# A change to a kernel

A Trainium2 kernel in raw Bass. Each change is traced through the code before it is run; then its result is given, and at the end why.

## The inputs

From the reference program:

~~~python
D_MODEL = 1024
BATCH = 1
SEQ = 256
DEPTH = 1
DEC_BATCH = 1
DEC_SEQ = 64
PAST_LEN = 256
CHUNK = 64
EPS = 1e-6
GDN_HEADS = 4
GDN_DK = 128
GDN_DV = 128
CONV_W = 4
GDN_QK = GDN_HEADS * GDN_DK
GDN_VW = GDN_HEADS * GDN_DV
CONV_DIM = 2 * GDN_QK + GDN_VW
MLA_HEADS = 4
Q_RANK = 384
KV_RANK = 256
NOPE_DIM = 128
ROPE_DIM = 64
V_DIM = 128
QK_DIM = NOPE_DIM + ROPE_DIM
ROPE_THETA = 10000.0
Q_BLOCK = 128
MIX_WIDTH = GDN_VW + MLA_HEADS * V_DIM
IN_WIDTH = CONV_DIM + GDN_VW + 2 * GDN_HEADS + Q_RANK + KV_RANK + ROPE_DIM
N_MEM = 256
MEM_HEADS = 4
MEM_HEAD_DIM = 128
N_EXPERTS = 32
TOP_K = 4
D_FF = D_MODEL
SWIGLU_ALPHA = 1.702
SWIGLU_LIMIT = 7.0
MOE_BLOCK = 128
kernel_name = 'hybrid_gdn_mla_memxattn_moe_stream_step'
F32 = jnp.float32
~~~

The reference program's inputs, by name, type and shape:

~~~text
x_prompt: float32 [1, 256, 1024]
x_sample: float32 [1, 64, 1024]
cache_kv_latent: float32 [1, 1, 256, 256]
cache_k_rope: float32 [1, 1, 256, 64]
state_gdn: float32 [1, 1, 4, 128, 128]
state_conv: float32 [1, 1, 3, 1536]
cache_mem_k: float32 [1, 1, 256, 4, 128]
cache_mem_v: float32 [1, 1, 256, 4, 128]
mem_prompt: float32 [1, 256, 1024]
norm_mix: float32 [1, 1024]
w_in: float32 [1, 1024, 2760]
conv_w: float32 [1, 4, 1536]
a_log: float32 [1, 4]
dt_bias: float32 [1, 4]
gdn_norm: float32 [1, 128]
q_a_norm: float32 [1, 384]
w_qb: float32 [1, 384, 768]
kv_a_norm: float32 [1, 256]
w_kvb: float32 [1, 256, 1024]
q_norm: float32 [1, 192]
k_nope_norm: float32 [1, 128]
k_rope_norm: float32 [1, 64]
w_out: float32 [1, 1024, 1024]
norm_mem: float32 [1, 1024]
mem_norm: float32 [1, 1024]
w_mq: float32 [1, 1024, 512]
w_mk: float32 [1, 1024, 512]
w_mv: float32 [1, 1024, 512]
mq_norm: float32 [1, 128]
mk_norm: float32 [1, 128]
w_mo: float32 [1, 512, 1024]
norm_ffn: float32 [1, 1024]
w_router: float32 [1, 1024, 32]
b_router: float32 [1, 32]
w_gu: float32 [1, 32, 1024, 2048]
b_gu: float32 [1, 32, 2048]
w_down: float32 [1, 32, 1024, 1024]
b_down: float32 [1, 32, 1024]
~~~

## The kernel

This version passes the check below. Parts that the changes do not touch are left out, as marked.

~~~python
from contextlib import ExitStack
import numpy as np
import concourse.bass as bass
from concourse import mybir
F32 = mybir.dt.float32
BF16 = mybir.dt.bfloat16
I32 = mybir.dt.int32
ALU = mybir.AluOpType
ACT = mybir.ActivationFunctionType
AX = mybir.AxisListType.X
P = 128
D = 1024
KD = D // P
SEQ, DEC, PAST = 256, 64, 256
T = SEQ + DEC
TB = (T + P - 1) // P
CH = 64
NC = T // CH
CONV_DIM, CW = 1536, 4
NU, NZ = CONV_DIM // P, 4
H, HD = 4, 128
Q_RANK, KV_RANK, ROPE = 384, 256, 64
QK = HD + ROPE
IN_W = 2760
AB0 = (NU + NZ) * P
CL0 = AB0 + 2 * H
CLW = Q_RANK + KV_RANK + ROPE
NKEY = SEQ + PAST + DEC
NMEM = 256
E, TOPK, FF = 32, 4, 1024
SLOTS = 64
EPS = 1e-6
ALPHA, LIMIT = 1.702, 7.0
NEG = -1e30
BIG = 3e38
XTRA = T // SLOTS - 1
LIST = 32
LEVELS = (1, 2, 4, 8, 16, 32)
C_ID, C_ONE, C_US, C_U, C_LV, C_IO, C_COS, C_SIN, C_AM, C_E3, C_TH, C_EV, C_MH = (
    0, 128, 256, 384, 448, 832, 1152, 1248, 1344, 1472, 1504, 1508, 1513)
C_N = 1520
# ... lines 42 to 53 left out
    half = ROPE // 2
# ... lines 55 to 66 left out
def trunk_kernel(nc, x_prompt, x_sample, cache_kv_latent, cache_k_rope, state_gdn, state_conv, cache_mem_k,
# ... lines 68 to 72 left out
    with ctx:
        def sb(name, cols, dt=F32, parts=P):
            return ctx.enter_context(nc.sbuf_tensor(name, [parts, cols], dt))
        sems = {}
        def sem(name):
            if name not in sems:
                sems[name] = ctx.enter_context(nc.semaphore(name))
            return sems[name]
        ONCE = {
# ... lines 82 to 89 left out
        def mark(name):
            return sem(next(engine for engine in ONCE if name in ONCE[engine]) + "_events")
        def at(name):
            engine = next(engine for engine in ONCE if name in ONCE[engine])
            return sem(engine + "_events"), ONCE[engine].index(name) + 1
        NORM = {"mem": 0, "x": KD, "x2n": 2 * KD, "x3n": 3 * KD}
        ATT = {"mla": 0, "mem": H * TB}
        RES = {"x2": (0, 0), "x3": (2 * TB, TB)}
        W = sb("weights", 24576)
        V = sb("stream", 8192)
        R = sb("small_weights", 4352)
        X = sb("x", TB * D)
        XS = sb("scaled", TB * D)
        HM = sb("hT", KD * T)
        KV = sb("mem_kv", 4096)
        CO = sb("const", C_N)
        GN = sb("gain_rows", 768)
        GC = sb("gain_cols", 64)
        SM = sb("stats", 480)
        PS = [ctx.enter_context(nc.psum_tensor(f"bank{i}", [P, 512], F32)) for i in range(8)]
# ... lines 110 to 129 left out
        UW = SEQ + DEC + 2 * (CW - 1)
# ... lines 131 to 138 left out
        x3 = X[:, :].rearrange("p (b d) -> p b d", b=TB)
        xs3 = XS[:, :].rearrange("p (b d) -> p b d", b=TB)
# ... lines 141 to 152 left out
        NP_ = NC * H
# ... lines 154 to 158 left out
        MT = W[0:CH, 7680:8960].rearrange("p (n i) -> p n i", n=NP_)
        KQ = W[0:CH, 8960:10240].rearrange("p (n i) -> p n i", n=NP_)
# ... lines 161 to 203 left out
        wmq_sb = W[:, 16384:20480].rearrange("p (k n) -> p k n", k=KD)
        wmo_sb = W[:, 20480:24576].rearrange("p (k n) -> p k n", k=4)
        gu_sb = W[:, 0:16384].rearrange("p (k n) -> p k n", k=KD)
        dn_sb = W[:, 16384:24576].rearrange("p (k n) -> p k n", k=KD)
        xparts = V[:, 0:4608].bitcast(BF16).rearrange("p (b s d) -> p b s d", b=TB, s=3)
        yacc = V[:, 4608:7168].rearrange("p (j n) -> p j n", j=NC)
        b3 = V[0:96, 7168:8192].bitcast(BF16)
        braw = V[0:96, 0:2048]
        bhi = V[0:96, 2048:3072].bitcast(BF16)
        bmid = V[0:96, 3072:4096].bitcast(BF16)
        bdn = V[0:E, 4608:5632]
        wr_sb = V[:, 5632:5888].rearrange("p (k n) -> p k n", k=KD)
        gateT = V[0:E, 5888:6272]
        bd = R[:, 0:640].rearrange("p (j t) -> p j t", j=NC)
        xgT = R[:, 640:1152].rearrange("p (k t) -> p k t", k=KD)
        gt_sb, sig_sb, up_sb = R[:, 1152:1664], R[:, 1664:2176], R[:, 2176:2688]
        act_sb = R[:, 2688:3200]
        actT = R[:, 3200:3712].rearrange("p (k t) -> p k t", k=4)
        y_sb = R[:, 3712:4224]
        sel = R[0:96, 4224:4256].bitcast(BF16)
        gcur = R[:, 4256:4261]
        gate = KV[:, 0:96].rearrange("p (b e) -> p b e", b=TB)
        gated = KV[:, 96:256].rearrange("p (j e) -> p j e", j=NC)
        rpos = KV[:, 256:355].rearrange("p (b e) -> p b e", b=TB)
        mask = KV[:, 356:452].rearrange("p (b e) -> p b e", b=TB)
        lg = KV[:, 452:560].rearrange("p (b e) -> p b e", b=TB)
        mrep = KV[:, 560:668].rearrange("p (b e) -> p b e", b=TB)
        top8 = KV[:, 668:692].rearrange("p (b e) -> p b e", b=TB)
        rep8 = KV[:, 692:716].rearrange("p (b e) -> p b e", b=TB)
        S = KV[:, 716:908].bitcast(BF16).rearrange("p (b a s) -> p b a s", b=TB, a=2)
        id3 = KV[0:96, 908:925].bitcast(BF16)
# ... lines 235 to 241 left out
        def bank(i, parts=P, **kw):
            return PS[i][0:parts, :]
        def view(i, pattern, parts=P, cols=512, dt=None, **kw):
            a = PS[i][0:parts, 0:cols]
            return a.rearrange(pattern, **kw)
        def bcast(ap, shape, *axes):
            for a in axes:
                ap = ap.unsqueeze(a)
            return ap.broadcast_to(shape)
        def pieces(f):
            return [(upad[:, f, 0:SEQ], 0, SEQ), (upad[:, f, SEQ + 3:SEQ + 3 + DEC], SEQ, DEC)]
# ... lines 253 to 255 left out
        for h in range(H):
            for b in range(TB):
                rows = P if b < 2 else DEC
                qs = slice(b * P, b * P + rows)
                ks = slice(0, (b + 1) * P) if b < 2 else slice(SEQ, NKEY)
                vs = [vk[:, i, h * P:(h + 1) * P] for i in range(b + 1)] if b < 2 else \
                    [vk[:, 2, h * P:(h + 1) * P], vk[:, 3, h * P:(h + 1) * P], vk[0:DEC, 4, h * P:(h + 1) * P]]
# ... lines 263 to 267 left out
        MIX = [("a", 0), ("lat", 0), ("b", 0), ("q", 0),
# ... lines 269 to 276 left out
        HEAD_NORMS = [used_at.index(m) for m in taken_at] + [len(used_at) + b for b in range(TB)]
        ROOTS_QK = 5
        block = ctx.enter_context(nc.Block())
        @block.sync
        def _(sp):
            def load(dst, src, name):
                sp.dma_start(dst, src).then_inc(sem(name), 16)
            def k_major(w, k0, k1):
                return w[k0 * P:k1 * P, :].rearrange("(k p) n -> p k n", p=P)
            def b_major(a):
                return a.rearrange("(b p) n -> p b n", p=P)
# ... lines 288 to 325 left out
            for n in range(2):
                load(wout_sb[:, 4 * n:4 * n + 4, :], k_major(w_out[0], 4 * n, 4 * n + 4), f"ld_wout{n}")
            sp.wait_ge(sem("cs_ev"), 6)
            sp.dma_start(p_conv[0, 0], cs_out[:, 0, :]).then_inc(sem("st_conv"), 16)
# ... lines 330 to 332 left out
            sp.wait_ge(sem("xpad"), 2)
            load(x3[:, 0:2, :], b_major(x_prompt[0]), "ld_x2")
            load(x3[0:DEC, 2, :], x_sample[0], "ld_x2")
            load(wmq_sb, k_major(w_mq[0], 0, KD), "ld_wmq")
            load(wmo_sb, k_major(w_mo[0], 0, 4), "ld_wmo")
            for k in range(KD):
                load(gu_sb[:, k, :], w_gu[0, 0, k * P:(k + 1) * P, :], f"ld_gu{k}")
            sp.wait_ge(sem("res_add"), RES["x2"][0] + 2 * TB)
            load(wr_sb, k_major(w_router[0], 0, KD), "ld_wr")
            for n in range(3):
                load(braw[32 * n:32 * n + 32, :], b_gu[0], "ld_bias")
            load(bdn, b_down[0], "ld_bias")
            sp.wait_ge(sem("res_add"), RES["x3"][0] + 2 * TB)
            for k in range(KD // 2):
                load(dn_sb[:, 2 * k:2 * k + 2, :], k_major(w_down[0, 0], 2 * k, 2 * k + 2), f"ld_dn{k}")
            def expert_loads(it, e):
                for k in range(KD):
                    sp.wait_ge(sem("gu_used"), it * KD + (k + 1))
                    sp.dma_start(gu_sb[:, k, :], w_gu[0, bass.ds(e, 1), k * P:(k + 1) * P, :]
                                 .rearrange("a p n -> p (a n)")).then_inc(sem(f"ld_gu{k}"), 16)
                for k in range(KD // 2):
                    sp.wait_ge(sem("dn_used"), it * (KD // 2) + (k + 1))
                    sp.dma_start(dn_sb[:, 2 * k:2 * k + 2, :], w_down[0, bass.ds(e, 1), 2 * k * P:(2 * k + 2) * P, :]
                                 .rearrange("a (k p) n -> p (a k) n", p=P)).then_inc(sem(f"ld_dn{k}"), 16)
            with sp.Fori(0, E - 1) as it:
                expert_loads(it, it + 1)
            sp.wait_ge(*at("list_ready"))
            n_extra = sp.value_load(xlist[0:1, 2 * LIST:2 * LIST + 1], min_val=0, max_val=LIST - 1)
            with sp.If(n_extra > 0):
                with sp.Fori(0, n_extra) as j:
                    e = sp.value_load(xlist[0:1, bass.ds(j, 1)], min_val=0, max_val=E - 1)
                    expert_loads(j + (E - 1), e)
            sp.wait_ge(*at("y_final"))
            for j in range(NC):
                dst = yp[0, j * CH:(j + 1) * CH, :] if j < SEQ // CH else ys[0]
                for half in range(2):
                    sp.dma_start(dst[:, 512 * half:512 * half + 512], yacc[64 * half:64 * half + 64, j, :])\
                      .then_inc(sem("st_out"), 16)
            for name, n in (("st_state", 2), ("st_lat", 4), ("st_conv", 2), ("st_mk", 1), ("st_out", 1 + 2 * NC)):
                sp.wait_ge(sem(name), 16 * n)
        @block.gpsimd
        def _(pool):
            done, taken = [0], 0
            pool.wait_ge(sem("ld_const"), 16)
            def root(tile):
                pool.wait_ge(sem("var_ready"), done[0] + 1)
                done[0] += 1
                pool.tensor_tensor(tile, tile, minus_half[0:tile.shape[0], :].broadcast_to(list(tile.shape)), ALU.pow).then_inc(sem("root_ready"), 1)
            def head_roots(n, rows, heads):
                for _ in range(n):
                    root(st[0:rows, 0:heads])
            root(st[:, 0:2])
            root(ssq[:, 0:3])
            head_roots(2, P, H)
            root(qk_ss)
            for n in range(3):
                root(st[:, 0:TB])
            for step, i in [s for s in MIX if s[0] in ("out", "q_norm", "k_norm")]:
                rows = CH if step == "out" else (DEC if (step, i) in (("q_norm", 2), ("k_norm", 4)) else P)
                root(head_ss[0:rows, HEAD_NORMS.index(taken) % 12, :])
                taken += 1
            root(ssq[:, 5:8])
            for rows in (P, P, DEC):
                root(head_ss[0:rows, HEAD_NORMS.index(taken) % 12, :])
                taken += 1
            root(ssq[:, 8:11])
            pool.wait_ge(*at("b3_ready"))
            for b in range(TB):
                pool.wait_ge(sem("res_scaled"), RES["x3"][1] + b + 1)
                pool.tensor_copy(xparts[:, b, 0, :], xs3[:, b, :]).then_inc(sem("part_step"), 1)
            pool.wait_ge(sem("rows_tr"), NORM["x3n"] + KD)
            for b in range(TB):
                pool.wait_ge(sem("part_step"), TB + 2 * b)
                pool.tensor_tensor(xs3[:, b, :], xs3[:, b, :], xparts[:, b, 0, :], ALU.subtract).then_inc(sem("part_step"), 1)
                pool.wait_ge(sem("part_step"), TB + 2 * b + 1)
                pool.tensor_copy(xparts[:, b, 1, :], xs3[:, b, :]).then_inc(sem("part_step"), 1)
                pool.wait_ge(sem("part_step"), TB + 2 * b + 2)
                pool.tensor_tensor(xparts[:, b, 2, :], xs3[:, b, :], xparts[:, b, 1, :], ALU.subtract)\
                    .then_inc(sem("parts_ready"), 1)
        @block.scalar
        def _(act):
            def run(out, in_, func=ACT.Copy, **kw):
                return act.activation(out, in_, func, **kw)
            act.dma_start(conv7[0:3, :], state_conv[0, 0]).then_inc(sem("ld_rows"), 16)
            act.dma_start(conv7[3:7, :], conv_w[0]).then_inc(sem("ld_rows"), 16)
            for src, r0, nr in ((norm_mix, 0, 8), (norm_mem, 8, 8), (mem_norm, 16, 8), (norm_ffn, 24, 8),
                                (q_a_norm, 32, 3), (k_nope_norm, 35, 1), (gdn_norm, 36, 1), (mq_norm, 37, 1)):
                act.dma_start(g_rows[r0:r0 + nr, :], src[0].rearrange("(k p) -> k p", p=P)).then_inc(sem("ld_rows"), 16)
            for src, c0, n in ((kv_a_norm, 0, 256), (q_norm, 256, 192), (k_rope_norm, 448, 64), (mk_norm, 512, 128),
                               (b_router, 640, 32), (dt_bias, 672, 4), (a_log, 676, 4)):
                act.dma_start(GN[:, c0:c0 + n], src.broadcast_to([P, n])).then_inc(sem("ld_gn"), 16)
            def squares(src, b, col, junk, tag):
                run(junk, src[:, b, :], ACT.Square, accum_out=ssq[:, col:col + 1]).then_inc(sem(tag), 1)
            def feature_major(n, banks, tag, dst, cols, gain, width):
                act.wait_ge(sem("rows_tr"), NORM[tag] + n + 1)
                run(dst[:, n, :], PS[banks[n % len(banks)]][:, 0:width], scale=gain[:, n:n + 1])\
                    .then_inc(sem("rows_ev"), 1)
            act.wait_ge(sem("ld_mem"), 16)
# ... lines 431 to 444 left out
            for b in range(TB):
                if b:
                    act.wait_ge(sem("x_sq"), b)
                squares(x3, b, b, W[:, 23104:24128], "x_sq")
            for b in range(2):
                act.wait_ge(sem("mk_mm"), b + 1)
# ... lines 451 to 507 left out
            run(sq8[:, :, SEQ:T], upad[:, 0:8, SEQ + 3:SEQ + 3 + DEC], ACT.Square).then_inc(sem("sq_ready"), 1)
            act.wait_ge(sem("rows_tr"), NORM["x"] + KD)
            for n in range(2 * NC):
                c = n // 2
# ... lines 512 to 530 left out
            def head_squares(srcs, rows, width, junk):
                n = events[0]
                if n:
                    act.wait_ge(sem("act_step"), n)
                for h, src in enumerate(srcs):
                    m = run(junk[0:rows, width * h:width * (h + 1)], src, ACT.Square,
                            accum_out=head_ss[0:rows, n % 12, h:h + 1])
                m.then_inc(sem("act_step"), 1)
                events[0] += 1
            def scan_b(c):
                act.wait_ge(sem("o_mm"), c + 1)
                head_squares([PS[4][0:CH, h * P:(h + 1) * P] for h in range(H)], CH, HD, W[:, 512:1280])
                if c:
                    act.wait_ge(sem("o_tr"), c)
                run(otok, PS[4][0:CH, :]).then_inc(sem("o_copy"), 1)
            def latents():
                for k in range(3):
                    act.wait_ge(sem("cl_tr"), k + 1)
                    run(cqT[:, k, :], PS[k % 2][:, 0:T], scale=c_qa[:, k:k + 1]).then_inc(sem("cq_ev"), 1)
                for k in range(2):
                    act.wait_ge(sem("cl_tr"), 4 + k)
                    run(latT[:, k, 0:SEQ], PS[0][:, 0:SEQ])
                    run(latT[:, k, SEQ:NKEY], PS[1][:, 0:PAST + DEC]).then_inc(sem("lat_ev"), 1)
                act.wait_ge(sem("cl_tr"), 7)
                run(kpeT[:, 0:SEQ], PS[2][0:ROPE, 0:SEQ])
                run(kpeT[:, SEQ + PAST:NKEY], PS[2][0:ROPE, SEQ:T])
                run(kpeT[:, SEQ:SEQ + PAST], PS[0][0:ROPE, 0:PAST]).then_inc(mark("kpe_ev"), 1)
            def q_project(b):
                rows = P if b < 2 else DEC
                act.wait_ge(sem("q_proj"), b + 1)
                head_squares([PS[h // 2][0:rows, QK * (h % 2):QK * (h % 2) + QK] for h in range(H)], rows, QK, W[:, 512:1280])
                if b:
                    act.wait_ge(sem("qT_tr"), b)
                else:
                    act.wait_ge(sem("st_mk"), 16)
                for half in range(2):
                    m = run(qraw[0:rows, 384 * half:384 * half + 384], PS[half][0:rows, 0:384])
                m.then_inc(sem("q_ev"), 1)
            def q_feature_major(b):
                rows = P if b < 2 else DEC
                act.wait_ge(sem("qT_tr"), b + 1)
                run(qTn[:, :, b * P:b * P + rows], PS[2][:, :].rearrange("p (h t) -> p h t", h=H)[:, :, 0:rows])
                run(qTr[:, :, b * P:b * P + rows], PS[7][0:ROPE, :].rearrange("p (h t) -> p h t", h=H)[:, :, 0:rows])\
                    .then_inc(sem("qT_ev"), 1)
            def kv_project(kb):
                rows = P if kb < 4 else DEC
                act.wait_ge(sem("kvl_mm"), 2 * kb + 1)
                head_squares([PS[0][0:rows, h * P:(h + 1) * P] for h in range(H)], rows, HD, W[:, 512:1280])
                if kb >= 2:
                    act.wait_ge(sem("kT_tr"), kb - 1)
                elif kb == 0:
                    act.wait_ge(sem("qT_tr"), TB)
                run(kraws[kb % 2][0:rows, :], PS[0][0:rows, :]).then_inc(sem("k_raw"), 1)
                act.wait_ge(sem("kvl_mm"), 2 * kb + 2)
                run(vk[0:rows, kb, :], PS[1][0:rows, :]).then_inc(sem("v_raw"), 1)
            def k_feature_major(kb):
                rows = P if kb < 4 else DEC
                act.wait_ge(sem("kT_tr"), kb + 1)
                run(kT[:, :, kb * P:kb * P + rows], PS[2][:, :].rearrange("p (h t) -> p h t", h=H)[:, :, 0:rows],
                    scale=c_kn).then_inc(sem("kT_ev"), 1)
# ... lines 591 to 633 left out
            for b in range(TB):
                act.wait_ge(sem("res_add"), RES["x2"][0] + 2 * b + 2)
                squares(x3, b, 5 + b, xs3[:, b, :], "res_sq")
            act.wait_ge(sem("res_mm"), RES["x2"][0] + 2 * TB)
            for k in range(KD):
                feature_major(k, (6, 7), "x2n", hT, None, c_mem, T)
            act.wait_ge(sem("rows_tr"), NORM["x2n"] + KD)
            for b in range(TB):
                rows = P if b < 2 else DEC
# ... lines 643 to 651 left out
            for b in range(TB):
                act.wait_ge(sem("res_add"), RES["x3"][0] + 2 * b + 2)
                squares(x3, b, 8 + b, xs3[:, b, :], "res_sq")
            for k in range(KD):
                feature_major(k, (6, 7), "x3n", hT, None, c_ffn, T)
            act.wait_ge(*at("top_ready"))
            for b in range(TB):
                rows = P if b < 2 else DEC
                run(gate[0:rows, b, :], lg[0:rows, b, 0:E], ACT.Exp, bias=ntop[0:rows, b:b + 1]).then_inc(sem("gate_exp"), 1)
            act.wait_ge(*at("gt_tr"))
            run(gateT, PS[3][0:E, 0:384]).then_inc(mark("gt_ev"), 1)
            def sigmoid(it):
                act.wait_ge(sem("gt_ready"), it + 1)
                run(sig_sb, gt_sb, ACT.Sigmoid, scale=ALPHA).then_inc(sem("sig_ready"), 1)
            def copies(it):
                act.wait_ge(sem("actT_tr"), it + 1)
                run(actT, PS[2][:, :].rearrange("p (k t) -> p k t", k=4)).then_inc(sem("actT_ev"), 1)
                act.wait_ge(sem("dn_used"), it * (KD // 2) + KD // 2)
                run(y_sb, PS[3][:, :]).then_inc(sem("y_ev"), 1)
            sigmoid(0)
            act.wait_ge(sem("y0_add"), 2 * TB)
            for j in range(NC):
                rows = slice(64 * (j % 2), 64 * (j % 2) + 64)
                for half in range(2):
                    act.dma_start(yacc[64 * half:64 * half + 64, j, :], x3[rows, j // 2, 512 * half:512 * half + 512])\
                        .then_inc(sem("ld_yacc"), 16)
                    act.dma_start(gated[64 * half:64 * half + 64, j, :], gate[rows, j // 2, :])\
                        .then_inc(sem("ld_yacc"), 16)
            copies(0)
            with act.Fori(1, E) as it:
                sigmoid(it)
                copies(it)
            act.wait_ge(*at("list_ready"))
            n_extra = act.value_load(xlist[0:1, 2 * LIST:2 * LIST + 1], min_val=0, max_val=LIST - 1)
            with act.If(n_extra > 0):
                with act.Fori(0, n_extra) as j:
                    sigmoid(j + E)
                    copies(j + E)
        @block.tensor
        def _(pe):
            def mm(out, lhsT, rhs, start=True, stop=True):
                return pe.matmul(out, lhsT, rhs, start=start, stop=stop)
            def tr(out, in_):
                return pe.transpose(out, in_, ident[0:in_.shape[0], 0:in_.shape[0]])
            def norm_transposes(src, nb, banks, tag):
                for k in range(KD):
                    if k >= len(banks):
                        pe.wait_ge(sem("rows_ev"), NORM[tag] + k - len(banks) + 1)
                    for b in range(nb):
                        m = tr(PS[banks[k % len(banks)]][:, b * P:(b + 1) * P], src[:, b, k * P:(k + 1) * P])
                    m.then_inc(sem("rows_tr"), 1)
            pe.wait_ge(sem("ld_const"), 16)
            pe.wait_ge(sem("ld_rows"), 160)
# ... lines 705 to 709 left out
            norm_transposes(mem3, 2, (0, 1), "mem")
            pe.wait_ge(sem("rows_ev"), NORM["mem"] + KD)
            pe.wait_ge(sem("ld_wmk"), 16)
            for b in range(2):
# ... lines 714 to 729 left out
            for b in range(2):
# ... lines 731 to 734 left out
                m.then_inc(sem("km_tr"), 1)
            pe.wait_ge(sem("rows_ev"), NORM["x"] + KD)
            for f in range(NU + NZ + 1):
                cols = slice(f * P, (f + 1) * P) if f < NU + NZ else slice(AB0, AB0 + 2 * H)
# ... lines 739 to 748 left out
            for n in range(2 * TB):
# ... lines 750 to 754 left out
                else:
                    pe.wait_ge(sem("rows_ev"), NORM["x"] + KD)
                for k in range(KD):
                    m = mm(PS[n % 2][0:rows, 0:c1 - c0], hT[:, k, b * P:b * P + rows],
# ... lines 759 to 779 left out
            pe.wait_ge(sem("root_ready"), ROOTS_QK)
# ... lines 781 to 844 left out
            def scan_a(c):
                s = 0 if c < 4 else 1
                pe.wait_ge(sem("w_ev"), c + 1)
                if c:
                    pe.wait_ge(sem("state_new"), c)
                else:
                    pe.wait_ge(*at("state0"))
                for h in range(H):
                    hs, i = slice(h * P, (h + 1) * P), 4 * c + h
                    mm(PS[3][0:CH, hs], TT2[:, i, 1, :], vtok[:, c, hs], True, False)
                    m = mm(PS[3][0:CH, hs], wT[:, i, :], gstate[:, s, hs], False, True)
                m.then_inc(sem("vn_mm"), 1)
            def scan_b(c):
                s = 0 if c < 4 else 1
                pe.wait_ge(sem("vn_ready"), c + 1)
                if c:
                    pe.wait_ge(sem("o_copy"), c)
                for h in range(H):
                    hs, i = slice(h * P, (h + 1) * P), 4 * c + h
                    mm(PS[5][:, hs], ktok[:, c, hs], vnew[:, hs])
                    mm(PS[4][0:CH, hs], qkn[:, h, c * CH:(c + 1) * CH], gstate[:, s, hs], True, False)
                    m = mm(PS[4][0:CH, hs], KQ[:, i, :], vnew[:, hs], False, True)
                m.then_inc(sem("o_mm"), 1)
            def scan_out(c):
                pe.wait_ge(sem("o_norm"), c + 1)
                if c:
                    pe.wait_ge(sem("gdn_mix"), c)
                for h in range(H):
                    m = tr(PS[6][:, h * CH:(h + 1) * CH], otok[:, h * P:(h + 1) * P])
                m.then_inc(sem("o_tr"), 1)
# ... lines 875 to 903 left out
            def q_project(b):
                rows = P if b < 2 else DEC
                if b:
                    pe.wait_ge(sem("q_ev"), b)
                else:
                    pe.wait_ge(sem("ld_wq"), 32)
                    pe.wait_ge(*at("kpe_ev"))
                for half in range(2):
                    for k in range(3):
                        m = mm(PS[half][0:rows, 0:384], cqT[:, k, b * P:b * P + rows],
                               wqb_sb[:, k, 384 * half:384 * half + 384], k == 0, k == 2)
                m.then_inc(sem("q_proj"), 1)
            def q_feature_major(b):
                rows = P if b < 2 else DEC
                pe.wait_ge(sem("q_ready"), b + 1)
                if b:
                    pe.wait_ge(sem("qT_ev"), b)
                for h in range(H):
                    tr(PS[2][:, h * P:h * P + rows], qraw[0:rows, h * QK:h * QK + P])
                for h in range(H):
                    m = tr(PS[7][0:ROPE, h * P:h * P + rows], qraw[0:rows, h * QK + P:(h + 1) * QK])
                m.then_inc(sem("qT_tr"), 1)
            wk4 = wkvb_sb.rearrange("p k (h n) -> p k h n", h=H)
            def kv_project(kb):
                rows = P if kb < 4 else DEC
                if kb:
                    pe.wait_ge(sem("k_raw"), kb)
                    pe.wait_ge(sem("v_raw"), kb)
                else:
                    pe.wait_ge(sem("q_ev"), TB)
                for part in range(2):
                    for k in range(2):
                        m = mm(PS[part][0:rows, :].rearrange("p (h n) -> p h n", h=H),
                               latT[:, k, kb * P:kb * P + rows], wk4[:, k, :, part * P:(part + 1) * P], k == 0, k == 1)
                    m.then_inc(sem("kvl_mm"), 1)
            def k_feature_major(kb):
                rows = P if kb < 4 else DEC
                pe.wait_ge(sem("k_norm"), kb + 1)
                if kb:
                    pe.wait_ge(sem("kT_ev"), kb)
                else:
                    pe.wait_ge(sem("qT_ev"), TB)
                for h in range(H):
                    m = tr(PS[2][:, h * P:h * P + rows], kraws[kb % 2][0:rows, h * P:(h + 1) * P])
                m.then_inc(sem("kT_tr"), 1)
# ... lines 949 to 1007 left out
            def project(tag, lhs, w, nk, loads, banks):
                for n in range(2 * TB):
                    b, half = n // 2, n % 2
                    rows = P if b < 2 else DEC
                    if n >= len(banks):
                        pe.wait_ge(sem("res_add"), RES[tag][0] + n - len(banks) + 1)
                    for k in range(nk):
                        if n == 0 and k % (nk // len(loads)) == 0:
                            pe.wait_ge(sem(loads[k // (nk // len(loads))]), 16)
                        m = mm(PS[banks[n % len(banks)]][0:rows, :], lhs[:, k, b * P:b * P + rows],
                               w[:, k, 512 * half:512 * half + 512], k == 0, k == nk - 1)
                    m.then_inc(sem("res_mm"), 1)
            project("x2", hT, wout_sb, KD, ["ld_wout0", "ld_wout1"], (0, 1, 2, 3))
            pe.wait_ge(sem("res_scaled"), RES["x2"][1] + TB)
            pe.wait_ge(sem("res_add"), RES["x2"][0] + 2 * TB)
            pe.wait_ge(sem("cs_ev"), 6)
            norm_transposes(xs3, TB, (6, 7), "x2n")
            pe.wait_ge(sem("rows_ev"), NORM["x2n"] + KD)
            pe.wait_ge(sem("ld_wmq"), 16)
            for b in range(TB):
# ... lines 1028 to 1043 left out
            project("x3", om, wmo_sb, 4, ["ld_wmo"], (0, 1, 2, 3))
            pe.wait_ge(sem("res_scaled"), RES["x3"][1] + TB)
            norm_transposes(xs3, TB, (6, 7), "x3n")
            pe.wait_ge(sem("rows_ev"), NORM["x3n"] + KD)
            pe.wait_ge(sem("res_add"), RES["x3"][0] + 2 * TB)
            pe.wait_ge(sem("ld_wr"), 16)
            for b in range(TB):
# ... lines 1051 to 1062 left out
            def gates_and_list():
# ... lines 1064 to 1069 left out
                for n in range(2 * TB):
                    b, half = n // 2, n % 2
                    rows = P if b < 2 else DEC
                    if n >= 4:
                        pe.wait_ge(sem("y0_add"), n - 3)
                    mm(PS[4 + n % 4][0:rows, :], gateT[:, b * P:b * P + rows], bdn[:, 512 * half:512 * half + 512])\
                        .then_inc(sem("y0_mm"), 1)
# ... lines 1077 to 1084 left out
            def gather(n):
                pe.wait_ge(sem("slots_ready"), n + 1)
                for k in range(KD):
                    for b in range(TB):
                        for s in range(3):
                            m = mm(PS[4][:, k * SLOTS:(k + 1) * SLOTS], xparts[:, b, s, k * P:(k + 1) * P],
                                   S[:, b, 0, :], b == 0 and s == 0, b == TB - 1 and s == 2)
                m.then_inc(sem("gather_mm"), 1)
                for b in range(TB):
                    m = pe.transpose(PS[5][:, 64 * b:64 * b + 64].bitcast(BF16), S[:, b, :, :].rearrange("p a s -> p (a s)"), identb)
                m.then_inc(sem("slots_tr"), 1)
# ... lines 1096 to 1123 left out
            def scatter(it):
                pe.wait_ge(sem("y_ev"), it + 1)
                pe.wait_ge(sem("bd_ready"), it + 1)
                for j in range(NC):
                    pe.wait_ge(sem("acc_done"), it * NC + max(j, 1))
                    mm(PS[6 + j % 2][:, :], bd[:, j, :], y_sb).then_inc(sem("scat_mm"), 1)
            pe.wait_ge(sem("parts_ready"), TB)
            gather(0)
            pe.wait_ge(sem("xg_ready"), 1)
            gate_up(0)
            gates_and_list()
            pe.wait_ge(sem("y0_add"), 2 * TB)
            gather(1)
            pe.wait_ge(*at("list_ready"))
# ... lines 1138 to 1154 left out
        def _(dve):
            steps = [0]
            def link(ins):
                steps[0] += 1
                ins.then_inc(sem("dve_step"), 1)
                dve.wait_ge(sem("dve_step"), steps[0])
            def tt(out, a, b, op):
                return dve.tensor_tensor(out, a, b, op)
            def ts(out, a, s1, s2=None, op0=ALU.mult, op1=None):
                if op1 is None:
                    return dve.tensor_scalar(out, a, s1, None, op0)
                return dve.tensor_scalar(out, a, s1, s2, op0, op1)
            roots = [0]
            def rooted(ins):
                roots[0] += 1
                ins.then_inc(sem("var_ready"), 1)
                dve.wait_ge(sem("root_ready"), roots[0])
            def rstd(dst, sums, n):
                rooted(ts(dst, sums, 1.0 / n, EPS, ALU.mult, ALU.add))
            def head_norm(x, sq, rows, heads, width, gain=None):
                s = st[0:rows, 0:heads]
                link(tt(sq, x, x, ALU.mult))
                link(dve.tensor_reduce(s, sq, AX, ALU.add))
                rstd(s, s, width)
                last = tt(x, x, bcast(s, [rows, heads, width], 2), ALU.mult)
                if gain is not None:
                    link(last)
                    last = tt(x, x, bcast(gain, [rows, heads, width], 1), ALU.mult)
                return last
            scaled = [0]
            def scale_heads(x, rows, width, gain=None):
                n = HEAD_NORMS.index(scaled[0])
                scaled[0] += 1
                s = head_ss[0:rows, n % 12, :]
                rstd(s, s, width)
                last = tt(x, x, bcast(s, [rows, H, width], 2), ALU.mult)
                if gain is not None:
                    link(last)
                    last = tt(x, x, bcast(gain, [rows, H, width], 1), ALU.mult)
                return last
            def rope(x, c, s, t):
                h = ROPE // 2
                x1, x2 = x[:, :, 0:h], x[:, :, h:ROPE]
                tt(t[0], x1, c, ALU.mult)
                tt(t[1], x2, s, ALU.mult)
                tt(t[2], x2, c, ALU.mult)
                link(tt(t[3], x1, s, ALU.mult))
                tt(x1, t[0], t[1], ALU.subtract)
                return tt(x2, t[2], t[3], ALU.add)
            dve.memset(x3[DEC:P, 2, :], 0.0).then_inc(sem("xpad"), 1)
            dve.memset(qk_ss, 1.0)
            dve.wait_ge(sem("mem_sq"), 2)
# ... lines 1207 to 1212 left out
            for b in range(2):
# ... lines 1214 to 1217 left out
                dve.wait_ge(sem("mk_ready"), b + 1)
            dve.wait_ge(sem("rows_tr"), NORM["mem"] + KD)
            dve.wait_ge(sem("km_tr"), 2)
            for b in range(TB):
                ts(xs3[:, b, :], x3[:, b, :], ssq[:, b:b + 1]).then_inc(sem("x_scaled"), 1)
            dve.wait_ge(sem("mv_mm"), 2)
            dve.wait_ge(sem("cols_ready"), 2)
# ... lines 1225 to 1247 left out
            def by_pair(a):
                return a.rearrange("p (c h) -> p c h", c=NC)
# ... lines 1250 to 1298 left out
            def level_mask(l):
                tt(cmasks[l % 2], MT, bcast(lvl_masks[:, l, :], full, 1), ALU.mult).then_inc(sem("cm_ready"), 1)
# ... lines 1301 to 1320 left out
            for l in range(1, len(LEVELS)):
# ... lines 1322 to 1327 left out
                for c in range(NC):
# ... lines 1329 to 1333 left out
                    t = TT2[:, 4 * c:4 * c + 4, :, :].rearrange("p n a i -> p (n a i)")
                    tt(t, t, PS[3 + c][0:CH, :], ALU.subtract).then_inc(sem("tt_ev"), 1)
            dve.wait_ge(sem("p_mm"), NC * (len(LEVELS) - 1))
            dve.wait_ge(sem("kv_ev"), 2 * NC)
# ... lines 1338 to 1348 left out
            def temps(tile, rows, n):
                return [tile[0:rows, 128 * i:128 * i + 32 * n].rearrange("p (n f) -> p n f", n=n) for i in range(4)]
            def scan_a(c):
                dve.wait_ge(sem("vn_mm"), c + 1)
                if c:
                    dve.wait_ge(sem("o_mm"), c)
                tt(vnew.rearrange("p (h d) -> p h d", h=H), PS[3][0:CH, :].rearrange("p (h d) -> p h d", h=H),
                   bcast(beta[:, 4 * c:4 * c + 4], [CH, H, HD], 2), ALU.mult).then_inc(sem("vn_ready"), 1)
            def scan_b(c):
                s = 0 if c < 4 else 1
                dve.wait_ge(sem("o_mm"), c + 1)
                if s:
                    dve.wait_ge(sem("ld_state"), 16)
                if c:
                    dve.wait_ge(sem("state_new"), c)
                for h in range(H):
                    g = gstate[:, s, h * P:(h + 1) * P]
                    m = dve.scalar_tensor_tensor(g, g, eglast[:, 4 * c + h:4 * c + h + 1], PS[5][:, h * P:(h + 1) * P],
                                                 ALU.mult, ALU.add)
                m.then_inc(sem("state_new"), 1)
            def scan_out(c):
                dve.wait_ge(sem("o_copy"), c + 1)
                scale_heads(otok.rearrange("p (h d) -> p h d", h=H), CH, HD).then_inc(sem("o_norm"), 1)
            def scan_mix(c):
                dve.wait_ge(sem("o_tr"), c + 1)
                dve.scalar_tensor_tensor(hT[:, 0:H, c * CH:(c + 1) * CH],
                                         PS[6][:, 0:256].rearrange("p (h t) -> p h t", h=H), c_gdn,
                                         ztile[:, :, c * CH:(c + 1) * CH], ALU.mult, ALU.mult)\
                    .then_inc(sem("gdn_mix"), 1)
            def q_norm(b):
                rows = P if b < 2 else DEC
                dve.wait_ge(sem("q_ev"), b + 1)
                q4 = qraw[0:rows, :].rearrange("p (h n) -> p h n", h=H)
                link(scale_heads(q4, rows, QK, g_q[0:rows, :]))
                tab = [bcast(t[0:rows, b, :], [rows, H, 32], 1) for t in (cos, sin)]
                rope(q4[:, :, P:QK], tab[0], tab[1], temps(W[:, 1280:1792], rows, H)).then_inc(sem("q_ready"), 1)
                dve.wait_ge(sem("q_ready"), b + 1)
            def k_norm(kb):
                rows = P if kb < 4 else DEC
                dve.wait_ge(sem("k_raw"), kb + 1)
                scale_heads(kraws[kb % 2][0:rows, :].rearrange("p (h n) -> p h n", h=H), rows, HD)\
                    .then_inc(sem("k_norm"), 1)
# ... lines 1391 to 1428 left out
            attention("mla", mla_units, QK ** -0.5)
            dve.memset(x3[DEC:P, 2, :], 0.0).then_inc(sem("xpad"), 1)
            def add_rows(tag, banks):
                for n in range(2 * TB):
                    b, half = n // 2, n % 2
                    rows = P if b < 2 else DEC
                    dve.wait_ge(sem("res_mm"), RES[tag][0] + n + 1)
                    xx = x3[0:rows, b, 512 * half:512 * half + 512]
                    tt(xx, xx, PS[banks[n % len(banks)]][0:rows, :], ALU.add).then_inc(sem("res_add"), 1)
            def scale_rows(tag, col):
                for b in range(TB):
                    dve.wait_ge(sem("res_sq"), RES[tag][1] + b + 1)
                rstd(ssq[:, col:col + 3], ssq[:, col:col + 3], D)
                for b in range(TB):
                    ts(xs3[:, b, :], x3[:, b, :], ssq[:, col + b:col + b + 1]).then_inc(sem("res_scaled"), 1)
            dve.wait_ge(sem("ld_x2"), 32)
            add_rows("x2", (0, 1, 2, 3))
            scale_rows("x2", 5)
            for b in range(TB):
                rows = P if b < 2 else DEC
                dve.wait_ge(sem("qm_ev"), b + 1)
                scale_heads(qmraw[0:rows, :].rearrange("p (h n) -> p h n", h=H), rows, HD).then_inc(sem("qm_ready"), 1)
                dve.wait_ge(sem("qm_ready"), b + 1)
            attention("mem", mem_units, HD ** -0.5)
            dve.wait_ge(sem("ld_bias"), 64)
            link(dve.tensor_copy(bhi, braw))
            link(tt(braw, braw, bhi, ALU.subtract))
            link(dve.tensor_copy(bmid, braw))
            link(tt(braw, braw, bmid, ALU.subtract))
            dve.tensor_copy(b3[0:32, :], bhi[0:32, :])
            dve.tensor_copy(b3[32:64, :], bmid[32:64, :])
            dve.tensor_copy(b3[64:96, :], braw[64:96, :]).then_inc(mark("b3_ready"), 1)
            add_rows("x3", (0, 1, 2, 3))
            scale_rows("x3", 8)
            dve.memset(gate, 0.0)
            dve.memset(mask, 0.0)
            dve.memset(rpos, -1.0)
            dve.memset(KV[0:96, 908:925], 0.0)
            dve.memset(lg[:, :, E:E + 4], BIG)
            dve.memset(rep8[:, :, 4:8], BIG)
            dve.memset(bd, 0.0)
            dve.tensor_copy(identb, ident)
            link(dve.memset(xlist, 0))
            dve.tensor_copy(id3[:, 0:E], CO[0:96, C_E3:C_E3 + E])
            dve.wait_ge(*at("lg_mm"))
            for b in range(TB):
                rows = P if b < 2 else DEC
                link(tt(lg[0:rows, b, 0:E], PS[0][0:rows, b * E:(b + 1) * E], g_router[0:rows, :], ALU.add))
                link(dve.max(top8[0:rows, b, :], lg[0:rows, b, 0:E]))
                dve.tensor_copy(rep8[0:rows, b, 0:TOPK], top8[0:rows, b, 0:TOPK])
# ... lines 1479 to 1486 left out
            link(dve.scalar_tensor_tensor(r, PS[1][:, 0:96].rearrange("p (b e) -> p b e", b=TB), 1.0, mask,
                                          ALU.add, ALU.mult))
            link(ts(r, r, 1.0, None, ALU.subtract))
            dve.wait_ge(*at("cnt_mm"))
            link(dve.tensor_copy(cnt, PS[2][0:E, 0:1]))
            link(ts(flags, CO[0:E, C_TH:C_TH + XTRA], cnt, None, ALU.is_lt))
            dve.tensor_reduce(tot, flags, AX, ALU.add).then_inc(mark("tot_ready"), 1)
            def gates():
                dve.wait_ge(sem("gate_exp"), TB)
                link(tt(gate, gate, mask, ALU.mult))
                for b in range(TB):
                    rows = P if b < 2 else DEC
                    link(dve.tensor_reduce(gsum[0:rows, b:b + 1], gate[0:rows, b, :], AX, ALU.add))
                    link(dve.reciprocal(gsum[0:rows, b:b + 1], gsum[0:rows, b:b + 1]))
                    link(ts(gate[0:rows, b, :], gate[0:rows, b, :], gsum[0:rows, b:b + 1]))
                dve.memset(KV[:, 1208:1209], 0.0).then_inc(mark("gate_ready"), 1)
            def bias_rows():
                for n in range(2 * TB):
                    b, half = n // 2, n % 2
                    rows = P if b < 2 else DEC
                    dve.wait_ge(sem("y0_mm"), n + 1)
                    xx = x3[0:rows, b, 512 * half:512 * half + 512]
                    tt(xx, xx, PS[4 + n % 4][0:rows, :], ALU.add).then_inc(sem("y0_add"), 1)
            def extra_list():
                dve.wait_ge(*at("start_mm"))
                link(dve.tensor_copy(start, PS[2][0:E, 8:9]))
                link(ts(pos4, CO[0:E, C_EV + 1:C_EV + 1 + XTRA], start, -1.0, ALU.add, ALU.add))
                sh = [E, XTRA, LIST]
                link(tt(hot, bcast(iota[0:E, 0:LIST], sh, 1), bcast(pos4, sh, 2), ALU.is_equal))
                tt(hot, hot, bcast(flags, sh, 2), ALU.mult).then_inc(mark("hot_ready"), 1)
                dve.wait_ge(*at("list_mm"))
                dve.tensor_copy(xlist[0:1, 0:2 * LIST + 1], PS[3][0:1, 0:2 * LIST + 1]).then_inc(mark("list_ready"), 1)
            def slots(e, first):
                sh = [P, TB, 2, SLOTS]
                rank = rpos[:, :, bass.ds(e, 1)]
                io = iota[:, 0:SLOTS] if first is None else iota[:, bass.ds(first, SLOTS)]
                tt(S, bcast(io, sh, 1, 1), bcast(rank, sh, 3), ALU.is_equal).then_inc(sem("slots_ready"), 1)
            def select(e):
                dve.tensor_copy(sel, id3[:, bass.ds(e, 1)].broadcast_to([96, SLOTS])).then_inc(sem("sel_ready"), 1)
            def rows_in(g):
                dve.wait_ge(sem("gather_mm"), g + 1)
                tt(xgT, PS[4][:, :].rearrange("p (k t) -> p k t", k=KD), bcast(c_ffn, [P, KD, SLOTS], 2), ALU.mult)\
                    .then_inc(sem("xg_ready"), 1)
            def rows_back(it, g):
                dve.wait_ge(sem("slots_tr"), g + 1)
                src = PS[5][:, 0:TB * 64].bitcast(BF16)[:, 0:T].rearrange("p (j t) -> p j t", j=NC)
                dve.tensor_copy(bd[0:64, :, 0:64], src[0:64])
                dve.tensor_copy(bd[64:128, :, 64:128], src[64:128]).then_inc(sem("bd_ready"), 1)
            def activations(it):
                dve.wait_ge(sem("gu_used"), it * KD + KD)
                ts(gt_sb, PS[0][:, :], LIMIT, None, ALU.min).then_inc(sem("gt_ready"), 1)
                ts(up_sb, PS[1][:, :], LIMIT, -LIMIT, ALU.min, ALU.max)
                dve.wait_ge(sem("sig_ready"), it + 1)
                tt(sig_sb, gt_sb, sig_sb, ALU.mult).then_inc(sem("glu_step"), 1)
                dve.wait_ge(sem("glu_step"), it + 1)
                dve.scalar_tensor_tensor(act_sb, up_sb, 1.0, sig_sb, ALU.add, ALU.mult).then_inc(sem("act_ready"), 1)
            def accumulate(it, e):
                dve.tensor_copy(gcur, gated[:, :, bass.ds(e, 1)].rearrange("p j a -> p (j a)")).then_inc(sem("gcur_ready"), 1)
                dve.wait_ge(sem("gcur_ready"), it + 1)
                for j in range(NC):
                    dve.wait_ge(sem("scat_mm"), it * NC + (j + 1))
                    dve.scalar_tensor_tensor(yacc[:, j, :], PS[6 + j % 2][:, :], gcur[:, j:j + 1], yacc[:, j, :],
                                             ALU.mult, ALU.add).then_inc(sem("acc_done"), 1)
            slots(0, None)
            select(0)
            gates()
            rows_in(0)
            rows_back(0, 0)
            slots(1, None)
            activations(0)
            bias_rows()
            extra_list()
            select(1)
            rows_in(1)
            dve.wait_ge(sem("ld_yacc"), 16 * 4 * NC)
            dve.memset(KV[:, 1209:1210], 0.0).then_inc(sem("acc_done"), 1)
            accumulate(0, 0)
            dve.wait_ge(sem("acc_done"), NC + 1)
            with dve.Fori(1, E) as it:
                rows_back(it, it)
                slots(it + 1, None)
                activations(it)
                select(it + 1)
                rows_in(it + 1)
                accumulate(it, it)
                dve.wait_ge(sem("acc_done"), it * NC + (NC + 1))
            n_extra = dve.value_load(xlist[0:1, 2 * LIST:2 * LIST + 1], min_val=0, max_val=LIST - 1)
            with dve.If(n_extra > 0):
                with dve.Fori(0, n_extra) as j:
                    e = dve.value_load(xlist[0:1, bass.ds(j, 1)], min_val=0, max_val=E - 1)
                    part = dve.value_load(xlist[0:1, bass.ds(j + LIST, 1)], min_val=1, max_val=XTRA)
# ... lines 1578 to 1587 left out
_INS = ['x_prompt', 'x_sample', 'cache_kv_latent', 'cache_k_rope', 'state_gdn', 'state_conv', 'cache_mem_k',
# ... lines 1589 to 1592 left out
_OUTS = [(1, SEQ, D), (1, DEC, D), (1, 1, SEQ, KV_RANK), (1, 1, SEQ, ROPE), (1, 1, H, HD, HD), (1, 1, 3, CONV_DIM),
         (1, 1, NMEM, H, HD), (1, 1, NMEM, H, HD), (1, 1, DEC, KV_RANK), (1, 1, DEC, ROPE), (1, 1, H, HD, HD),
         (1, 1, 3, CONV_DIM)]
def kernel(**inputs):
    import concourse.bacc as bacc
    from concourse.bass_utils import run_bass_kernel_spmd
    nc = bacc.Bacc("TRN2", target_bir_lowering=False, num_devices=1)
    arrays, args = {}, []
    for name in _INS:
        a = np.ascontiguousarray(inputs[name])
        arrays[f"in_{name}"] = a
        args.append(nc.dram_tensor(f"in_{name}", a.shape, F32, kind="ExternalInput").ap())
    arrays["in_consts"] = constants()
    args.append(nc.dram_tensor("in_consts", (P, C_N), F32, kind="ExternalInput").ap())
    for i, shape in enumerate(_OUTS):
        args.append(nc.dram_tensor(f"out_{i}", shape, F32, kind="ExternalOutput").ap())
# ... lines 1609 to 1612 left out
~~~

## The check

Each version is built for the chip and then run in the instruction-level simulator with its race detector on. The run must end, and the outputs must be finite and agree with the reference within bounds. A version can fail by a data race, a semaphore race, a deadlock, NaN or inf, wrong values, a read of memory that it has not written, or a refusal by the build. The simulator fills memory that was never written with NaN and refuses most reads of bytes that still belong to an earlier tile.

## Change 1, to the kernel above

~~~diff
--- before.py
+++ after.py
@@ -216,6 +216,7 @@
         gateT = V[0:E, 5888:6272]
         bd = R[:, 0:640].rearrange("p (j t) -> p j t", j=NC)
         xgT = R[:, 640:1152].rearrange("p (k t) -> p k t", k=KD)
+        x_rest = R[:, 640:3712].rearrange("p (b d) -> p b d", b=TB)
         gt_sb, sig_sb, up_sb = R[:, 1152:1664], R[:, 1664:2176], R[:, 2176:2688]
         act_sb = R[:, 2688:3200]
         actT = R[:, 3200:3712].rearrange("p (k t) -> p k t", k=4)
@@ -345,23 +346,36 @@
             sp.wait_ge(sem("res_add"), RES["x3"][0] + 2 * TB)
             for k in range(KD // 2):
                 load(dn_sb[:, 2 * k:2 * k + 2, :], k_major(w_down[0, 0], 2 * k, 2 * k + 2), f"ld_dn{k}")
-            def expert_loads(it, e):
+            def gate_up_loads(it, e):
                 for k in range(KD):
                     sp.wait_ge(sem("gu_used"), it * KD + (k + 1))
                     sp.dma_start(gu_sb[:, k, :], w_gu[0, bass.ds(e, 1), k * P:(k + 1) * P, :]
                                  .rearrange("a p n -> p (a n)")).then_inc(sem(f"ld_gu{k}"), 16)
+            def down_loads(it, e):
                 for k in range(KD // 2):
                     sp.wait_ge(sem("dn_used"), it * (KD // 2) + (k + 1))
                     sp.dma_start(dn_sb[:, 2 * k:2 * k + 2, :], w_down[0, bass.ds(e, 1), 2 * k * P:(2 * k + 2) * P, :]
                                  .rearrange("a (k p) n -> p (a k) n", p=P)).then_inc(sem(f"ld_dn{k}"), 16)
-            with sp.Fori(0, E - 1) as it:
-                expert_loads(it, it + 1)
+            gate_up_loads(0, 1)
+            sp.wait_ge(sem("y0_add"), 2 * TB)
+            for odd in range(2):
+                rows = slice(64 * odd, 64 * odd + 64)
+                nb = (NC + 1 - odd) // 2
+                for half in range(2):
+                    dst = slice(64 * half, 64 * half + 64)
+                    load(yacc[dst, odd::2, :], x3[rows, 0:nb, 512 * half:512 * half + 512], "ld_yacc")
+                    load(gated[dst, odd::2, :], gate[rows, 0:nb, :], "ld_yacc")
+            down_loads(0, 1)
+            with sp.Fori(1, E - 1) as it:
+                gate_up_loads(it, it + 1)
+                down_loads(it, it + 1)
             sp.wait_ge(*at("list_ready"))
             n_extra = sp.value_load(xlist[0:1, 2 * LIST:2 * LIST + 1], min_val=0, max_val=LIST - 1)
             with sp.If(n_extra > 0):
                 with sp.Fori(0, n_extra) as j:
                     e = sp.value_load(xlist[0:1, bass.ds(j, 1)], min_val=0, max_val=E - 1)
-                    expert_loads(j + (E - 1), e)
+                    gate_up_loads(j + (E - 1), e)
+                    down_loads(j + (E - 1), e)
             sp.wait_ge(*at("y_final"))
             for j in range(NC):
                 dst = yp[0, j * CH:(j + 1) * CH, :] if j < SEQ // CH else ys[0]
@@ -396,19 +410,6 @@
                 root(head_ss[0:rows, HEAD_NORMS.index(taken) % 12, :])
                 taken += 1
             root(ssq[:, 8:11])
-            pool.wait_ge(*at("b3_ready"))
-            for b in range(TB):
-                pool.wait_ge(sem("res_scaled"), RES["x3"][1] + b + 1)
-                pool.tensor_copy(xparts[:, b, 0, :], xs3[:, b, :]).then_inc(sem("part_step"), 1)
-            pool.wait_ge(sem("rows_tr"), NORM["x3n"] + KD)
-            for b in range(TB):
-                pool.wait_ge(sem("part_step"), TB + 2 * b)
-                pool.tensor_tensor(xs3[:, b, :], xs3[:, b, :], xparts[:, b, 0, :], ALU.subtract).then_inc(sem("part_step"), 1)
-                pool.wait_ge(sem("part_step"), TB + 2 * b + 1)
-                pool.tensor_copy(xparts[:, b, 1, :], xs3[:, b, :]).then_inc(sem("part_step"), 1)
-                pool.wait_ge(sem("part_step"), TB + 2 * b + 2)
-                pool.tensor_tensor(xparts[:, b, 2, :], xs3[:, b, :], xparts[:, b, 1, :], ALU.subtract)\
-                    .then_inc(sem("parts_ready"), 1)
         @block.scalar
         def _(act):
             def run(out, in_, func=ACT.Copy, **kw):
@@ -669,14 +670,6 @@
                 act.wait_ge(sem("dn_used"), it * (KD // 2) + KD // 2)
                 run(y_sb, PS[3][:, :]).then_inc(sem("y_ev"), 1)
             sigmoid(0)
-            act.wait_ge(sem("y0_add"), 2 * TB)
-            for j in range(NC):
-                rows = slice(64 * (j % 2), 64 * (j % 2) + 64)
-                for half in range(2):
-                    act.dma_start(yacc[64 * half:64 * half + 64, j, :], x3[rows, j // 2, 512 * half:512 * half + 512])\
-                        .then_inc(sem("ld_yacc"), 16)
-                    act.dma_start(gated[64 * half:64 * half + 64, j, :], gate[rows, j // 2, :])\
-                        .then_inc(sem("ld_yacc"), 16)
             copies(0)
             with act.Fori(1, E) as it:
                 sigmoid(it)
@@ -1460,6 +1453,17 @@
             dve.tensor_copy(b3[64:96, :], braw[64:96, :]).then_inc(mark("b3_ready"), 1)
             add_rows("x3", (0, 1, 2, 3))
             scale_rows("x3", 8)
+            for b in range(TB):
+                dve.tensor_copy(xparts[:, b, 0, :], xs3[:, b, :]).then_inc(sem("part_step"), 1)
+            for b in range(TB):
+                dve.wait_ge(sem("part_step"), b + 1)
+                tt(x_rest[:, b, :], xs3[:, b, :], xparts[:, b, 0, :], ALU.subtract).then_inc(sem("part_step"), 1)
+            for b in range(TB):
+                dve.wait_ge(sem("part_step"), TB + b + 1)
+                dve.tensor_copy(xparts[:, b, 1, :], x_rest[:, b, :]).then_inc(sem("part_step"), 1)
+            for b in range(TB):
+                dve.wait_ge(sem("part_step"), 2 * TB + b + 1)
+                tt(xparts[:, b, 2, :], x_rest[:, b, :], xparts[:, b, 1, :], ALU.subtract).then_inc(sem("parts_ready"), 1)
             dve.memset(gate, 0.0)
             dve.memset(mask, 0.0)
             dve.memset(rpos, -1.0)
@@ -1558,7 +1562,7 @@
             extra_list()
             select(1)
             rows_in(1)
-            dve.wait_ge(sem("ld_yacc"), 16 * 4 * NC)
+            dve.wait_ge(sem("ld_yacc"), 16 * 8)
             dve.memset(KV[:, 1209:1210], 0.0).then_inc(sem("acc_done"), 1)
             accumulate(0, 0)
             dve.wait_ge(sem("acc_done"), NC + 1)
~~~

### Trace

1. The hunks in order.
   - Views: adds `x_rest = R[:, 640:3712]`, 3 x 1024 fp32 per partition, over `xgT`, `gt_sb`, `sig_sb`, `up_sb`, `act_sb` and `actT`.
   - Sync: splits `expert_loads` into `gate_up_loads` and `down_loads`, peels trip 0, and puts eight `ld_yacc` DMAs between its halves after `y0_add >= 6`.
   - GpSimd: removes the split of `xs3` into `xparts`, with its waits on `b3_ready`, `res_scaled`, `rows_tr` and `part_step`.
   - Scalar: removes the wait on `y0_add` and twenty `ld_yacc` DMAs.
   - Vector: adds the split after `scale_rows("x3", 8)`, using `x_rest`, `part_step` and `parts_ready`.
   - Vector: the wait on `ld_yacc` becomes `16 * 8`.

2. Shape of `x_rest`. 3712 - 640 = 3072 = 3 x 1024, so the rearrange with `b=TB` is exact. It starts after `bd` (0:640) and ends before `y_sb` (3712). `R` itself does not grow. The later tenants are written by `rows_in(0)` and `activations(0)` on Vector, after the split in its queue, or by Scalar after `gt_ready` or `actT_tr`, which follow those. Earlier tenants of `R` are in views left out. The printed order has Vector pass `res_mm` for all of `x3`, so TensorE has finished the memory attention by then.

3. Do the peeled loads keep their counts? Trip 0 waits `gu_used` at 1 to 8 and later `dn_used` at 1 to 4. `Fori(1, E - 1)` starts at it=1 with `gu_used >= 9`, e=2, and ends at it=30 with e=31. The extra loop starts from 31 as before. Each queue of weights receives one DMA per expert, so the counts agree.

4. The new yacc DMAs. For odd=0, nb=(5+1)//2=3 and `odd::2` names j=0,2,4. For odd=1, nb=5//2=2 and it names j=1,3. Source and destination are [64, 3, 512] or [64, 2, 512], and [64, nb, 32] for `gated`. Row j comes from block j//2 and half j%2, as in the old code. Count: 2 x 2 x 2 = 8 DMAs, 128 in all, which equals `16 * 8`. The wait asks for the full total, so the warning of the Trainium skill, DMA: Bandwidth & Descriptors, about intermediate values of a shared semaphore does not bite.

5. Could moving them to Sync deadlock? Sync reaches `y0_add >= 6` after `gu_used >= 8`, which `gate_up(0)` supplies. TensorE then runs `gates_and_list()`, whose printed part needs `y0_add` from `bias_rows`; neither needs expert 1's weights. `down_loads(0, 1)` comes after the yacc DMAs and is needed only by trip 1. Vector's `accumulate(0, 0)` waits for 128, which needs only those DMAs. No cycle among the printed lines.

6. Is the memory of these DMAs free and final? `yacc` at V 4608:7168 overlays `bdn`, `wr_sb` and `gateT`, last read by TensorE before `y0_mm` 6, and `y0_add` 6 follows. `gate` is finished in `gates()`, which precedes `bias_rows()` on Vector with links. That closes it.

7. Operands of the new Vector code. Copies from fp32 to bf16, and subtractions with one fp32 and one bf16 SBUF input, all start at partition 0. The quadrant rule therefore holds, and GpSimd performed the same mixed arithmetic. Splitting through `x_rest` gives high, middle and low parts with the same values. `xs3` is no longer overwritten, so losing the wait on `rows_tr` exposes nothing: TensorE's transposes and Vector both only read it.

8. `xparts` overlays `braw`, `bhi` and `bmid` (V 0:4096). Their last readers are the three copies into `b3` on Vector. Six `add_rows` and `rstd` stand between, and `rstd` waits for `root_ready`, which Pool gives only after Vector's `var_ready`. That increment follows those copies in Vector's FIFO, so the removed `b3_ready` wait is replaced. TensorE still reaches `b3` through `parts_ready`, incremented later by Vector.

9. `part_step` on its new sole producer. Copies bring it to 3; the second loop waits for 1, 2, 3 and raises it to 6; the third waits for 4, 5, 6 and raises it to 9; the fourth waits for 7, 8, 9. Every read of `xparts[:, b, 0, :]`, `x_rest` and `xparts[:, b, 1, :]` is covered. `parts_ready` reaches 3, which is TB.

10. Who orders the first read of `xs3`? `scale_rows` ends with `ts(xs3[:, b, :], x3[:, b, :], ssq[:, col + b:col + b + 1]).then_inc(sem("res_scaled"), 1)` for b=0,1,2, and waits on nothing afterwards. The next Vector instruction is `dve.tensor_copy(xparts[:, b, 0, :], xs3[:, b, :])` for b=0. The removed Pool loop had `pool.wait_ge(sem("res_scaled"), RES["x3"][1] + b + 1)` here; the new loop has no counterpart.

11. Does queue order close this? The queue is FIFO, but the Trainium skill, VectorE: DVE Perf Modes, says that the drain does not make a same-engine read-after-write safe, and that a same-engine read after write is treated as needing a semaphore. It also notes that one intervening op removed the stale read as measured; between the write and the read of block b stand two others, so silicon may well return fresh values. That is timing, not an ordering edge. The kernel's own style fits: `link`, `glu_step` and `gcur_ready` all put a wait on a Vector write before Vector reads it. The new loops do so too for `part_step`.

12. Trip by trip: b=0 reads `xs3` block 0 with no wait since its write; b=1 and b=2 likewise. The wait `part_step >= 1` comes only after all three copies have issued, so it orders the subtraction's read of `xs3` but not the copies' reads. Three writes of 1024 columns by 128 partitions are therefore read with no semaphore edge.

13. Weighing. Counts, shapes, overlays and the deadlock question close. The remaining fault is the unordered write of `xs3` by `scale_rows` and read by the first `tensor_copy` loop on Vector, on every schedule. The values would probably be right, but a race detector that asks for a semaphore between them would stop there. The forecast is a data race on `xs3`; the doubt is whether the detector accepts same-queue distance.

Verdict before the run: it fails with a data race (chance of passing: 22 in 100).

### Result

The version failed with a data race.

~~~text
RaceCondition: Single-core race (core 0)
READ(scaled) without proper synchronization with prior op WRITE(scaled) which is DVE instruction #457, but this READ is only synchronized with DVE instructions through #456.
Prior Instruction I-4439 : DVE TensorScalarPtr wait:S[root_ready]>=26 out=[dt.float32@scaled_set:[[3072, 128], [1, 1024]]] in=[dt.float32@x_set:[[3072, 128], [1, 1024]], dt.float32@stats_set+372:[[480, 128], [1, 1]]] op0=AluOpType.mult reverse0=False op1=AluOpType.bypass reverse1=False apply_transpose=False is_tensor_scalar_addr=False is_scalar_tensor_tensor=False is_tensor_tensor_scan=False negate_second_output=False  update:S[res_scaled]++1
Current Instruction I-4442 : DVE TensorCopy out=[dt.bfloat16@stream_set:[[16384, 128], [1, 1024]]] in=[dt.float32@scaled_set:[[3072, 128], [1, 1024]]]  update:S[part_step]++1
~~~

## Trying a fix

Step 10 found it. I-4439 is the `ts` in `scale_rows` that writes `scaled` and raises `res_scaled`; I-4442, the first split copy, reads it with synchronization only through #456, not #457. Each copy needs its block's `res_scaled` wait, at TB + b + 1, restored on Vector.

~~~diff
--- before.py
+++ after.py
@@ -1455,4 +1455,5 @@
             scale_rows("x3", 8)
             for b in range(TB):
+                dve.wait_ge(sem("res_scaled"), RES["x3"][1] + b + 1)
                 dve.tensor_copy(xparts[:, b, 0, :], xs3[:, b, :]).then_inc(sem("part_step"), 1)
             for b in range(TB):
~~~

`scale_rows` raises `res_scaled` to 3 for x2 and to 6 for x3, so waits for 4, 5 and 6 cover exactly the three blocks and cannot deadlock, since all producers are earlier in the same queue. The later subtractions inherit these waits. The remaining risk is a fault hidden so far: an earlier tenant of `x_rest` in left-out lines, or the moved `ld_yacc` DMAs. The printed orderings make both unlikely. Chance of passing: 88 in 100.

The patched version passed the check.

The run confirms that waits for 4, 5 and 6 on `res_scaled` are enough for the race detector and that no later fault shows in the simulator; the patched version was not run on a chip. The patch cures the fault: each copy now waits for the write of its own block. It gives up no part of the change, and the printed split loops show no other place to mend.

## Why change 1 failed

The deciding rule is in the Trainium skill (VectorE: DVE Perf Modes): queue order does not make a same-engine read after a write safe. Before the change, Pool's wait on `res_scaled`, block by block, protected these reads. The page also measured that one intervening DVE op removes the stale read; two stand between write and read of every block, so a chip would likely read fresh values, but without the wait the code relies on timing.

The trace in hindsight. The forecast was right. Steps 10, 11 and 12 decided it, and they hold: the missing wait, queue order rejected as protection, and all three blocks covered.

The result settles step 13's doubt whether the detector accepts distance in the queue: it does not. The patched version passed, which bears out in the simulator what step 5 says of a deadlock, the overlays of steps 2, 6 and 8 and the counts of steps 3, 4 and 9. Steps 2 and 5 leaned on left-out lines for earlier tenants of `R` and for parts of the TensorE code. No second fault showed.

To carry over. When a consumer moves onto the engine that produced its operand, carry over the wait it had on the producer's semaphore, unless another semaphore wait or an explicit drain already covers that write: Vector queue order alone does not order a read after a write.
